# A change to a kernel

A Trainium2 kernel in raw Bass. Each change is traced through the code before it is run; then its result is given, and at the end why.

## The inputs

From the reference program:

~~~python
D_MODEL = 1024
BATCH = 1
SEQ = 512
DEPTH = 2
N_MIXERS = 2
N_SSD_LAYERS = (DEPTH + 1) // 2
N_DSA_LAYERS = DEPTH // 2
EPS = 1e-6
SSD_EXPAND = 2
SSD_D_INNER = SSD_EXPAND * D_MODEL
SSD_HEAD_DIM = 64
SSD_HEADS = SSD_D_INNER // SSD_HEAD_DIM
SSD_GROUPS = 8
SSD_HEADS_PER_GROUP = SSD_HEADS // SSD_GROUPS
SSD_STATE = 128
SSD_CONV = 4
SSD_CHUNK = 128
SSD_GN = SSD_GROUPS * SSD_STATE
SSD_CONV_DIM = SSD_D_INNER + 2 * SSD_GN
SSD_PROJ = SSD_D_INNER + SSD_CONV_DIM + SSD_HEADS
ATT_HEADS = 16
ATT_KV_HEADS = 4
ATT_Q_PER_KV = ATT_HEADS // ATT_KV_HEADS
ATT_HEAD_DIM = 64
IDX_HEADS = 8
IDX_HEAD_DIM = 64
TOPK_MAX = 256
Q_BLOCK = 128
DSA_Q_END = ATT_HEADS * ATT_HEAD_DIM
DSA_K_END = DSA_Q_END + ATT_KV_HEADS * ATT_HEAD_DIM
DSA_V_END = DSA_K_END + ATT_KV_HEADS * ATT_HEAD_DIM
DSA_QI_END = DSA_V_END + IDX_HEADS * IDX_HEAD_DIM
DSA_KI_END = DSA_QI_END + IDX_HEAD_DIM
DSA_PROJ = DSA_KI_END + IDX_HEADS
MOE_GROUPS = 4
MOE_EXPERTS_PER_GROUP = 4
MOE_TOPK = 2
~~~

The reference program's inputs, by name, type and shape:

~~~text
x: float32 [1, 512, 1024]
c: float32 [1, 1024]
ada_w: float32 [2, 1024, 6144]
ada_b: float32 [2, 6144]
norm_mix: float32 [2, 1024]
norm_ffn: float32 [2, 1024]
ssd_w_in: float32 [1, 1024, 6176]
ssd_conv_w: float32 [1, 4, 4096]
ssd_conv_b: float32 [1, 4096]
ssd_dt_bias: float32 [1, 32]
ssd_a_log: float32 [1, 32]
ssd_d: float32 [1, 32]
ssd_norm: float32 [1, 2048]
ssd_w_out: float32 [1, 2048, 1024]
dsa_w_in: float32 [1, 1024, 2120]
dsa_q_norm: float32 [1, 64]
dsa_k_norm: float32 [1, 64]
dsa_w_out: float32 [1, 1024, 1024]
moe_w_group: float32 [2, 1024, 4]
moe_b_group: float32 [2, 4]
moe_w_expert: float32 [2, 1024, 16]
moe_b_expert: float32 [2, 16]
moe_w1: float32 [2, 16, 1024, 256]
moe_w3: float32 [2, 16, 1024, 256]
moe_w2: float32 [2, 16, 256, 1024]
~~~

## The kernel

This version passes the check below. Parts that the changes do not touch are left out, as marked.

~~~python
from contextlib import ExitStack
import numpy as np
import concourse.bass as bass
from concourse import mybir
F32 = mybir.dt.float32
I32 = mybir.dt.int32
ALU = mybir.AluOpType
ACT = mybir.ActivationFunctionType
AX = mybir.AxisListType
P = 128
D = 1024
SEQ = 512
NT = SEQ // P
KD = D // P
# ... lines 15 to 17 left out
DI = 2048
G = 8
HEADS = 32
HD = 64
NS = 128
GC = DI // G
JH = HEADS // G
OFF_Z, OFF_X, OFF_B, OFF_C, OFF_DT = 0, DI, 2 * DI, 2 * DI + G * NS, 2 * DI + 2 * G * NS
CT = DI // P
CONV_TILES = (DI + 2 * G * NS) // P
# ... lines 28 to 36 left out
NE = NG * EG
# ... lines 38 to 40 left out
OVER = 2 * SEQ // (HALF + 1)
# ... lines 42 to 52 left out
BY_LAYER = ("pe_t", "t_ev0", "t_ev1", "pe_h", "a_mt", "d_hid", "pe_ht", "a_ht", "pe_o", "d_yo",
            *(f"y_stored_{i}" for i in range(2)), *(f"exp13_{s}" for s in range(6)), *(f"exp2_{s}" for s in range(6)))
# ... lines 55 to 61 stand in the diff
}
CREDIT = ("pe_df", "pe_st", "pe_yt", "d_bt", "a_ex", "a_yn", "a_ye", "d_skip", "d_cb", "d_w", "d_y", "d_st", "d_mu",
          "d_ad", "p_y")
def build(nc, t):
    with ExitStack() as ctx:
        def sb(name, shape, dt=F32):
            return ctx.enter_context(nc.sbuf_tensor(name, shape, dt))
        sems = {}
        def sem(name):
            if name.split(".")[0] not in BY_LAYER:
                name = name.split(".")[0]
            name = SECOND_LIFE.get(name, (name, 0))[0]
            if name not in sems:
                sems[name] = ctx.enter_context(nc.semaphore(name.replace(".", "_l")))
            return sems[name]
        def count(name, value):
            base, _, use = name.partition(".")
            if use and base in BY_LAYER:
                value = value + SECOND_LIFE.get(name, (name, 0))[1]
            elif use:
                value = value + (int(use) - (base == "x_up")) * PER_USE[base]
            return value + (base in CREDIT)
        def due(value):
            return not isinstance(value, int) or value > 0
# ... lines 86 to 95 left out
            return NP - 3 + ob // 2 + 1 if ob < 6 else NP + ob - 6 + 1
# ... lines 97 to 102 stand in the diff
        bank = [ctx.enter_context(nc.psum_tensor(f"bank{i}", [P, 512], F32)) for i in range(8)]
        xn_dram = [nc.dram_tensor(f"xn_rows{l}", (SEQ, D), F32, kind="Internal").ap() for l in range(2)]
        y_dram = nc.dram_tensor("slot_rows", (NB * P, D), F32, kind="Internal").ap()
        x = sb("x_res", [P, NT, D])
        xn = sb("xn", [P, NT, D])
# ... lines 108 to 114 stand in the diff
        fold = sb("fold", [P, 32])
        iota = sb("iota", [P, P])
        iota_b = sb("iota_b", [P, NB])
        row64 = sb("row64", [P, NE])
        over_base = sb("over_base", [P, NE])
# ... lines 120 to 122 left out
        cond = sb("cond", [P, KD])
        modcol = sb("modcol", [P, 12, KD])
        adab = sb("adab", [P, 12, KD])
        normw = sb("normw", [P, 4, KD])
        acol = sb("acol", [P, 4, KD])
# ... lines 128 to 151 left out
        hT = hT_flat.rearrange("p (k t) -> p k t", k=KD)
        cv = Carve()
        yT = cv(CT, SEQ)
        zs = [cv(NT, GC) for _ in range(2)]
        upad_at = cv.at
        upad = [cv(516) for _ in range(2)]
        cacc = [cv(SEQ) for _ in range(2)]
        th = [cv(SEQ) for _ in range(2)]
# ... lines 160 to 176 stand in the diff
        mv = Carve()
        xg = [mv(D) for _ in range(2)]
        xgT = [mv(KD, P) for _ in range(2)]
# ... lines 180 to 184 left out
        gatebc = mv(D)
# ... lines 186 to 195 left out
        tot, over, cumi, base2 = (mv(NE) for _ in range(4))
        past = mv(NT, NE)
        first, slf, rowf, blk = (mv(2, NT) for _ in range(4))
# ... lines 199 to 238 left out
        w2s = [s.rearrange("p (k n) -> p k n", k=2) for s in down_parts]
# ... lines 240 to 245 stand in the diff
        wqi = wts[:, 4096:8192].rearrange("p (k f) -> p k f", k=KD)
        wo_dsa = ada_buf.rearrange("p (c n) -> p c n", c=KD)
        w_in = t["ssd_w_in"][0].rearrange("(p k) n -> p k n", k=KD)
        ada_d = t["ada_w"].rearrange("l (p k) (j n) -> l j p k n", k=KD, j=6)
        dsa_in = t["dsa_w_in"][0].rearrange("(p k) n -> p k n", k=KD)
        def bc(ap, n):
            return ap.unsqueeze(2).broadcast_to([ap.shape[0], ap.shape[1], n])
        def rep(ap, n):
            return ap.unsqueeze(1).broadcast_to([ap.shape[0], n, ap.shape[1]])
# ... lines 255 to 263 left out
        def _(sp):
            def load_ada(i, buf, s):
                sp.dma_start(buf, ada_d[i // 6, i % 6]).then_inc(s, 16)
            def load_group(g, par):
                s = sem(f"group_w{par}")
                for dst, col, n in ((0, OFF_X, GC), (GC, OFF_B, NS), (GC + NS, OFF_C, NS), (GC + 2 * NS, OFF_Z, GC)):
                    sp.dma_start(gw[par][:, :, dst:dst + n], w_in[:, :, bass.DynSlice(g * n + col, n)]).then_inc(s, 16)
            sp.dma_start(x[:], t["x"][0].rearrange("(t p) d -> p t d", p=P)).then_inc(sem("x_in"), 16)
            for n in range(2):
                for q in range(4):
                    sp.dma_start(ada[n][:, 2 * q:2 * q + 2], ada_d[0, n][:, 2 * q:2 * q + 2]).then_inc(sem(f"ada_first{n}{q}"), 16)
            load_group(0, 0)
            load_group(1, 1)
            sp.wait_ge(sem("pe_ada"), 1)
            load_ada(2, ada[0], sem("ada_in"))
            def ssd_loads(g, par, last):
# ... lines 280 to 282 left out
                sp.wait_ge(sem("pe_ad"), g + 1)
# ... lines 284 to 294 left out
            for g in range(G):
# ... lines 296 to 303 left out
                if g == 0:
                    for n in range(0, OVER * P, SEQ):
                        rows = min(SEQ, OVER * P - n)
# ... lines 307 to 374 left out
        def _(pool):
            credit(pool, [n for n in CREDIT if n[0] == "p" and n[1] == "_"])
            def mask(tile, inside, fill, op, step):
                pool.memset(tile[:], inside)
                pool.drain()
                pool.affine_select(out=tile[:], in_=tile[:], compare_op=op, fill=fill, base=0,
# ... lines 381 to 387 stand in the diff
            pool.iota(iota[:], pattern=[[1, P]], base=0, channel_multiplier=0, allow_small_or_imprecise_dtypes=True)
# ... lines 389 to 398 left out
            def norm(i):
                pool.wait_ge(sem(f"n_sq.{i}"), count(f"n_sq.{i}", NT))
                pool.tensor_scalar(rstd[:, i], ssq[:, i], 1.0 / D, EPS, ALU.mult, ALU.add)
                pool.drain()
                pool.tensor_tensor(rstd[:, i], rstd[:, i], expo[:, 0:NT], ALU.pow).then_inc(sem(f"n_rs.{i}"), 1)
            norm(0)
            def params(gn, par):
# ... lines 406 to 429 stand in the diff
                        pool.wait_ge(sem("pe_st"), count("pe_st", g * (NT - 1) + j))
                    pool.tensor_tensor(xd.rearrange("p (h d) -> p h d", d=HD), xdt.rearrange("p (h d) -> p h d", d=HD),
                                       bc(dte[:, j, bass.DynSlice(g * JH, JH)], HD), ALU.mult).then_inc(sem("p_xd"), 1)
# ... lines 433 to 436 left out
                pool.tensor_tensor(yb, yb, zs[par][:, j], ALU.mult).then_inc(sem("p_y"), 1)
# ... lines 438 to 440 left out
                pool.tensor_tensor(yrs, yrs, expo[:, 0:1], ALU.pow).then_inc(sem("p_rs"), 1)
# ... lines 442 to 453 stand in the diff
            group(G - 2, 0, False)
            group(G - 1, 1, True)
            def moe(l):
                norm(1 + 2 * l)
# ... lines 458 to 460 left out
                def gather(b):
                    if due(2 * (b - 1)):
                        pool.wait_ge(sem(f"pe_t.{l}"), count(f"pe_t.{l}", 2 * (b - 1)))
                    pool.indirect_dma_start(xg[b % 2], None, xn_dram[l],
                                            bass.IndirectOffsetOnAxis(ap=idx[:, b:b + 1], axis=0)).then_inc(sem(f"gath{l}_{b % 2}"), 16)
# ... lines 466 to 494 left out
        def _(pe):
# ... lines 496 to 513 stand in the diff
            def gate(i, banks):
                for k in range(KD):
                    last = pe.matmul(bank[banks[k // 4]][:, (k % 4) * P:(k % 4 + 1) * P],
                                     modcol[:, 3 * i + 2, k:k + 1].broadcast_to([P, P]), ident[:], start=True, stop=True)
# ... lines 518 to 524 left out
            def narrow_sum(n, out, parts, cols):
                pe.wait_ge(sem("a_parts"), n)
                width = cols.stop - cols.start
                for tt in range(NT):
                    last = pe.matmul(out[:, tt * width:(tt + 1) * width], parts[:, tt * P:(tt + 1) * P], fold[:, cols],
# ... lines 530 to 545 stand in the diff
            def project_x(gn, par, j):
                n = gn * NT + j
# ... lines 548 to 552 left out
            def project_z(gn, par, j):
# ... lines 554 to 556 left out
                for k in range(KD):
                    last = mm(bank[2][:, 0:GC], hT[:, k, j * P:(j + 1) * P],
                              gw[par][:, k, 2 * GC:], k, KD)
                last.then_inc(sem("pe_z"), 1)
            def scan_in(g, par, j):
# ... lines 562 to 569 stand in the diff
                if due(g * (NT - 1) + j):
                    pe.wait_ge(sem("d_bt"), count("d_bt", g * (NT - 1) + j))
                for i in range(3 if j < NT - 1 else 2):
# ... lines 573 to 589 stand in the diff
                    pe.wait_ge(sem("d_y"), count("d_y", m))
# ... lines 591 to 599 left out
                if j < NT - 1:
                    pe.wait_ge(sem("p_xd"), g * (NT - 1) + j + 1)
                    pe.wait_ge(sem("d_bt"), count("d_bt", g * (NT - 1) + j + 1))
# ... lines 603 to 612 stand in the diff
            pe.wait_ge(sem("group_w0"), 64)
# ... lines 614 to 618 left out
            pe.matmul(bank[4][:, 0:P], upto[:], aa.rearrange("p c h -> p (c h)"), start=True, stop=True)
# ... lines 620 to 632 stand in the diff
                        project_x(g + 1, 1 - par, j)
                    elif j == 0:
# ... lines 635 to 652 stand in the diff
            def project(c, tt):
                for hh in range(2):
                    last = mm(bank[2 * tt + hh][:], yT[:, c, tt * P:(tt + 1) * P],
                              wo_ssd[(c // 2) % 2][:, c % 2, hh * 512:(hh + 1) * 512], c, CT)
# ... lines 657 to 669 left out
            def moe(l):
# ... lines 671 to 676 left out
                narrow_sum(2 + 2 * l, bank[4], rt_parts, slice(0, NG + NE)).then_inc(sem(f"pe_rt.{l}"), 1)
# ... lines 678 to 680 left out
                pe.matmul(bank[5][:, NT * NE:2 * NT * NE], ones[:], m2, start=True, stop=True).then_inc(sem(f"pe_rank.{l}"), 1)
# ... lines 682 to 685 left out
                def turn_rows(b):
                    par = b % 2
                    pe.wait_ge(sem(f"gath{l}_{par}"), 16 * (b // 2) + 16)
# ... lines 689 to 767 left out
                for first_ob in range(0, OVER, 5):
                    with filled(pe, filling, first_ob):
                        for ob in range(first_ob, first_ob + 5):
                            with filled(pe, filling, ob):
# ... lines 772 to 777 left out
                                        turn_rows(NP + ob + 2)
# ... lines 779 to 786 stand in the diff
            hT_ready(2)
# ... lines 788 to 790 left out
            for j in range(5):
# ... lines 792 to 797 left out
                if j == 1:
                    narrow_sum(3, bank[2], wi_parts, slice(32 - IH, 32)).then_inc(sem("pe_wi"), 1)
            pe.wait_ge(sem("a_qi"), 5)
            def index(tt):
# ... lines 802 to 804 left out
                for h in range(IH):
# ... lines 806 to 808 left out
                    rows = slice((h % 2) * HD, (h % 2 + 1) * HD)
# ... lines 810 to 844 left out
            def scores(u):
                tt, kv = u // 4, u % 4
                w = (tt + 1) * P
                for i in range(4):
                    h = 4 * kv + i
                    rows = slice((h % 2) * HD, (h % 2 + 1) * HD)
# ... lines 851 to 915 left out
        def _(act):
            credit(act, [n for n in CREDIT if n[0] == "a"])
            def copy(out, in_):
                return act.activation(out, in_, ACT.Copy)
            def squares(i):
                for tt in range(NT):
                    if i > 0:
                        act.wait_ge(sem("x_up"), (i - 1) * NT + tt + 1)
                    act.activation(xn[:, tt], x[:, tt], ACT.Square, accum_out=ssq[:, i, tt:tt + 1]).then_inc(sem(f"n_sq.{i}"), 1)
            def norm(i):
# ... lines 926 to 949 stand in the diff
            norm(0)
            parts_out(1, dt_parts, bank[5])
            act.wait_ge(sem("d_v"), 1)
            act.activation(s2, s2, ACT.Exp)
            act.activation(alog, alog, ACT.Exp).then_inc(sem("a_dt"), 1)
            def conv_in(gn, par, j):
                n = gn * NT + j
                if j == 0:
                    act.wait_ge(sem("p_gp"), gn + 1)
# ... lines 959 to 962 left out
                act.activation(cacc[j % 2], bank[j % 2][:], ACT.Identity, bias=gp[par][:, j, 4:5],
                               scale=gp[par][:, j, 3:4]).then_inc(sem("a_xe"), 1)
# ... lines 965 to 968 left out
            def z_tanh(gn, j):
# ... lines 970 to 973 left out
                act.activation(zt, bank[2][:, 0:GC], ACT.Tanh, scale=0.5).then_inc(sem("a_zt"), 1)
# ... lines 975 to 977 left out
            act.wait_ge(sem("d_cs"), 1)
            act.activation(ea, acs, ACT.Exp)
# ... lines 980 to 985 stand in the diff
            for j in range(2, NT):
# ... lines 987 to 1003 stand in the diff
                    act.activation(yn, yb, ACT.Square, scale=0.5 * GC ** -0.5, accum_out=yss).then_inc(sem("a_sq"), 1)
                    if not last:
                        z_tanh(g + 1, j)
# ... lines 1007 to 1024 stand in the diff
                act.wait_ge(sem(f"x_up.{i}"), count(f"x_up.{i}", NT))
# ... lines 1026 to 1032 left out
                act.wait_ge(sem(f"n_xn.{i}"), count(f"n_xn.{i}", NT))
                act.dma_start(xn_dram[l].rearrange("(t p) d -> p t d", p=P), xn[:]).then_inc(sem(f"xn_stored.{l}"), 16)
# ... lines 1035 to 1037 left out
                act.activation(gsh, gsh, ACT.Exp).then_inc(sem(f"a_r.{l}"), 1)
                act.wait_ge(sem(f"d_e.{l}"), count(f"d_e.{l}", 1))
                act.activation(g2, g2, ACT.Exp).then_inc(sem(f"a_r.{l}"), 1)
                def turned(b):
# ... lines 1042 to 1045 left out
                    for k in range(4):
                        act.activation(xgT[par][:, 4 + k, :], bank[1][:, k * P:(k + 1) * P], ACT.Identity,
                                       bias=modcol[:, 3 * i, 4 + k:5 + k], scale=acol[:, i, 4 + k:5 + k])
                    act.drain().then_inc(sem(f"t_ev1.{l}"), 1)
                def gate_tanh(b):
# ... lines 1051 to 1054 left out
                    act.activation(mth, bank[2 + par][:, 0:FH], ACT.Tanh, scale=0.5).then_inc(sem(f"a_mt.{l}"), 1)
                def hidden_turned(b):
# ... lines 1057 to 1059 left out
                    copy(hidT.rearrange("p a b -> p (a b)"), bank[4][:, 0:2 * P]).then_inc(sem(f"a_ht.{l}"), 1)
# ... lines 1061 to 1108 left out
            def turned_qk(tt):
                for gi in (0, 1, 2):
# ... lines 1111 to 1113 left out
                    act.activation(dst, bank[6 + n % 2][:].rearrange("p (a b) -> p a b", b=P), ACT.Copy,
                                   scale=qkw[:, gi // 2:gi // 2 + 1]).then_inc(sem("qk_ev"), 1)
# ... lines 1116 to 1147 left out
            def rinv_out(u):
# ... lines 1149 to 1152 left out
                copy(rbc, bank[4 + n % 2][:]).then_inc(sem("a_pt"), 1)
# ... lines 1154 to 1163 left out
        def _(dve):
# ... lines 1165 to 1168 left out
            def ts_(out, a, s1_, s2_, op0, op1=ALU.bypass):
                if s2_ is None:
                    dve.tensor_scalar(out, a, s1_, None, op0)
                else:
                    dve.tensor_scalar(out, a, s1_, s2_, op0, op1)
                dve.drain()
# ... lines 1175 to 1179 left out
            def ada_sum(buf, chunks, out=None):
                for k in chunks:
                    if k == 0:
                        ins = dve.tensor_scalar(buf[:, 0], buf[:, 0], cond[:, 0:1], None, ALU.mult)
                    else:
                        ins = stt(out if k == KD - 1 and out is not None else buf[:, 0], buf[:, k], cond[:, k:k + 1],
                                  buf[:, 0], ALU.mult, ALU.add)
# ... lines 1187 to 1194 stand in the diff
                    dve.tensor_scalar(xn[:, tt], x[:, tt], rstd[:, i, tt:tt + 1], None, ALU.mult).then_inc(sem(f"n_xn.{i}"), 1)
                if i == 0:
                    first_pieces()
                dve.drain()
                stt(acol[:, i], modcol[:, 3 * i + 1], 1.0, normw[:, i], ALU.add, ALU.mult).then_inc(sem(f"n_col.{i}"), 1)
# ... lines 1200 to 1206 stand in the diff
                    dve.wait_ge(sem(f"pe_gate.{i}"), count(f"pe_gate.{i}", hh + 1))
# ... lines 1208 to 1232 stand in the diff
            ts_(s3, s1, -1.0, None, ALU.mult)
            dve.tensor_tensor(s2, s1, s3, ALU.min).then_inc(sem("d_v"), 1)
            ts_(s1, s1, 0.0, None, ALU.max)
# ... lines 1236 to 1248 left out
            stt(aa, dt, -1.0, rep(alog, NT), ALU.mult, ALU.mult).then_inc(sem("d_a"), 1)
            dve.wait_ge(sem("pe_cs"), 1)
# ... lines 1251 to 1256 left out
            dve.drain().then_inc(sem("d_cs"), 1)
            dve.wait_ge(sem("a_dec"), 1)
            dve.drain().then_inc(sem("d_dt"), 1)
            def conv(gn, par, j):
                n = gn * NT + j
                dve.wait_ge(sem("a_xe"), n + 1)
                for k in range(3):
                    ins = stt(cacc[j % 2], upad[j % 2][:, k:k + SEQ], gp[par][:, j, k:k + 1], cacc[j % 2], ALU.mult, ALU.add)
                    if k < 2:
                        dve.drain()
                ins.then_inc(sem("d_cv"), 1)
# ... lines 1268 to 1271 left out
            def z_silu(gn, par, j):
                n = gn * NT + j
                dve.wait_ge(sem("a_zt"), n + 1)
                stt(zs[par][:, j], zt, 1.0, bank[2][:, 0:GC], ALU.add, ALU.mult).then_inc(sem("d_zs"), 1)
            for j in range(NT):
                conv(0, 0, j)
                z_silu(0, 0, j)
# ... lines 1279 to 1285 stand in the diff
                    dve.wait_ge(sem("pe_xt"), m + 1)
                    dve.tensor_tensor(heads(xdt), heads(bank[3][:, 0:GC]), bc(dt[:, j, hs], HD), ALU.mult).then_inc(sem("d_xdt"), 1)
                    if due(m):
                        dve.wait_ge(sem("p_y"), count("p_y", m))
                    dve.tensor_tensor(heads(skip), heads(bank[3][:, 0:GC]), bc(dsk[:, hs], HD), ALU.mult).then_inc(sem("d_skip"), 1)
# ... lines 1291 to 1295 left out
                    dve.tensor_tensor(cbm, bank[5][:, 0:P], upto[:], ALU.mult).then_inc(sem("d_cb"), 1)
# ... lines 1297 to 1302 stand in the diff
                    if j == 0:
                        dve.tensor_copy(yb, bank[6][:, 0:GC]).then_inc(sem("d_y"), 1)
                    else:
                        dve.tensor_tensor(heads(yb), heads(bank[6][:, GC:2 * GC]), bc(ea[:, j, hs], HD), ALU.mult)
                        dve.drain()
                        dve.tensor_tensor(yb, yb, bank[6][:, 0:GC], ALU.add).then_inc(sem("d_y"), 1)
                    if j == 0:
                        dve.wait_ge(sem("pe_st"), count("pe_st", g * (NT - 1) + j + 1))
                        dve.tensor_copy(state, bank[7][:, 0:GC]).then_inc(sem("d_st"), 1)
                    elif j < NT - 1:
# ... lines 1313 to 1315 left out
                        dve.tensor_tensor(state, state, bank[7][:, 0:GC], ALU.add).then_inc(sem("d_st"), 1)
                    if not last:
                        conv(g + 1, 1 - par, j)
                        z_silu(g + 1, 1 - par, j)
# ... lines 1320 to 1340 stand in the diff
                ada_sum(ada[0], range(KD), late_sum[n]).then_inc(sem("d_late"), 1)
            for tt in range(NT):
                dve.wait_ge(sem("pe_wo"), CT // 2 - 2 + tt + 1)
# ... lines 1344 to 1347 left out
                dve.tensor_tensor(x[:, tt], x[:, tt], xn[:, tt], ALU.add).then_inc(sem("x_up.1"), 1)
            def onehot(dst, vals, mx):
# ... lines 1350 to 1353 left out
                tt_(dst, cand, bc(g3, 4), ALU.is_equal)
            def moe(l):
# ... lines 1356 to 1363 stand in the diff
                dve.wait_ge(sem(f"rt_in.{l}"), count(f"rt_in.{l}", 80))
                tt_(lg, bank[4][:, 0:80].rearrange("p (t e) -> p t e", e=20), rep(rtb, NT), ALU.add)
                onehot(goh, lg[:, :, 0:NG], mx1)
                dve.tensor_tensor(gsh, lg[:, :, 0:NG], bc(mx1, 4), ALU.subtract).then_inc(sem(f"d_g.{l}"), 1)
                by_group = [P, NT, NG, EG]
                group = goh.unsqueeze(3).broadcast_to(by_group)
# ... lines 1370 to 1545 left out
            def mask_scores(u):
# ... lines 1547 to 1550 left out
                for i in range(4):
                    dve.wait_ge(sem("pe_s"), 4 * u + i + 1)
                    dve.tensor_tensor_reduce(out=Sm[u % 2][:, i, 0:w], in0=bank[i][:, 0:w], in1=sel[:, tt, 0:w],
                                             scale=HD ** -0.5, scalar=-3e38, op0=ALU.add, op1=ALU.max,
# ... lines 1555 to 1567 left out
            def output(tt, hh):
# ... lines 1569 to 1572 left out
                ins = dve.tensor_tensor(x[:, tt, half], x[:, tt, half], xo[hh], ALU.add)
# ... lines 1574 to 1606 left out
~~~

## The check

Each version is built for the chip and then run in the instruction-level simulator with its race detector on. The run must end, and the outputs must be finite and agree with the reference within bounds. A version can fail by a data race, a semaphore race, a deadlock, NaN or inf, wrong values, a read of memory that it has not written, or a refusal by the build. The simulator fills memory that was never written with NaN and refuses most reads of bytes that still belong to an earlier tile.

## Change 1, to the kernel above

~~~diff
--- before.py
+++ after.py
@@ -55,7 +55,7 @@
 SECOND_LIFE = {
     **{f"exp13_{s}.1": (f"ada_first0{s}", 16) for s in range(4)}, "exp13_4.1": ("ada_first10", 16), "exp13_5.1": ("ada_first11", 16),
     "exp2_0.1": ("group_w0", 16 * G * 2), "exp2_1.1": ("group_w1", 16 * G * 2), "exp2_2.1": ("wo_in0", 64), "exp2_3.1": ("wo_in1", 64),
-    "exp2_4.1": ("ada_first12", 16), "exp2_5.1": ("ada_first13", 16), "y_stored_0.1": ("c_in", 16), "y_stored_1.1": ("par_in", 160),
+    "exp2_4.1": ("ada_first12", 16), "exp2_5.1": ("ada_first13", 16), "y_stored_0.1": ("c_in", 64), "y_stored_1.1": ("par_in", 112),
     "pe_t.1": ("pe_x", G * NT), "t_ev0.1": ("d_cv", G * NT), "t_ev1.1": ("a_xe", G * NT), "pe_h.1": ("pe_y", G * NT),
     "a_mt.1": ("a_th", G * NT), "d_hid.1": ("d_zs", G * NT), "pe_ht.1": ("pe_xt", G * NT), "a_ht.1": ("a_zt", G * NT),
     "pe_o.1": ("pe_cb", G * NT), "d_yo.1": ("d_xdt", G * NT),
@@ -97,6 +97,8 @@
         def over_use(ob):
             s = over_slot(ob)
             return sum(1 for p in range(NP) if p % 3 == s // 2) + sum(1 for o in range(ob) if over_slot(o) == s)
+        def norm_bank(i, k):
+            return bank[k % 2] if i > 0 else bank[k % 6]
         def credit(eng, names):
             for name in names:
                 eng.sem_inc(sem(name), 1)
@@ -108,7 +110,6 @@
         wts = sb("wts", [P, 4 * EXPERT_SLOT])
         ident = sb("ident", [P, P])
         upto = sb("upto", [P, P])
-        after = sb("after", [P, P])
         before = sb("before", [P, P])
         causal = sb("causal", [P, P])
         ones = sb("ones", [P, P])
@@ -160,17 +161,21 @@
         xdt, skip, xd, yb, yn, zt, state = (cv(GC) for _ in range(7))
         decay, wmat = cv(JH, P), cv(JH, P)
         btok, cbm = cv(P), cv(P)
-        tria = [cv(JH, P) for _ in range(2)]
+        falls = cv(JH, P)
         dtw = xd.rearrange("p (k h) -> p k h", h=HEADS)
         s1, s2 = (v.rearrange("p (t h) -> p t h", h=HEADS) for v in (btok, cbm))
         dt, aa, acs, ea, dte, s3 = (cv(NT, HEADS) for _ in range(6))
         dtb, alog, dsk = cv(HEADS), cv(HEADS), cv(HEADS)
         dt_parts = cacc[1]
         prow, brow = th[0][:, 0:P], th[1][:, 0:P]
+        ada_col = cv(KD)
         cwT = cv(5, CONV_TILES)
         nwT = cv(CT)
         gp = [cv(4, 5) for _ in range(2)]
         gn_w = [cv(2) for _ in range(2)]
+        gacs = [cv(NT, JH) for _ in range(2)]
+        acsT = cv(P)
+        gsel = [cv(NT) for _ in range(2)]
         yss, yrs = cv(1), cv(1)
         gatebc0 = zs[0].rearrange("p a b -> p (a b)")
         xbcT = [xn_flat[:, i * 2048:(i + 1) * 2048].rearrange("p (a b) -> p a b", b=SEQ) for i in range(2)]
@@ -240,6 +245,8 @@
         gw = [s.rearrange("p (k f) -> p k f", k=KD) for s in slot[0:2]]
         wo_ssd = [hT_flat[:, i * 2048:(i + 1) * 2048].rearrange("p (c n) -> p c n", c=2) for i in range(2)]
         ada = [ada_buf.rearrange("p (k n) -> p k n", k=KD), yT.rearrange("p c t -> p (c t)").rearrange("p (k n) -> p k n", k=KD)]
+        small_rows = zs[1].rearrange("p a b -> p (a b)")[0:16, :]
+        ada_pick = cv(GC)
         late_sum = [zs[1].rearrange("p a b -> p (a b)"), work[:, upad_at:upad_at + D]]
         wq = [ada_buf[:, i * 4096:(i + 1) * 4096].rearrange("p (k f) -> p k f", k=KD) for i in range(2)]
         wkv = wts[:, 0:4096].rearrange("p (k f) -> p k f", k=KD)
@@ -381,7 +388,6 @@
                                    pattern=[[-step, P]], channel_multiplier=step)
             mask(ident, 0.0, 1.0, ALU.not_equal, 1)
             mask(upto, 1.0, 0.0, ALU.is_ge, -1)
-            mask(after, 1.0, 0.0, ALU.is_gt, 1)
             mask(before, 1.0, 0.0, ALU.is_gt, -1)
             mask(causal, 0.0, NEG, ALU.is_ge, 1)
             pool.memset(ones[:], 1.0)
@@ -406,24 +412,21 @@
                 pool.tensor_copy(gp[par][:, 0:2, :], cwT[:, :, bass.DynSlice(gn * 2, 2)].rearrange("p a c -> p c a"))
                 pool.tensor_copy(gp[par][:, 2:3, :], cwT[:, :, bass.DynSlice(gn + CT, 1)].rearrange("p a c -> p c a"))
                 pool.tensor_copy(gp[par][:, 3:4, :], cwT[:, :, bass.DynSlice(gn + CT + G, 1)].rearrange("p a c -> p c a"))
+                pool.drain().then_inc(sem("p_gp"), 1)
+            def norm_weights(gn, par):
                 pool.tensor_copy(gn_w[par], nwT[:, bass.DynSlice(gn * 2, 2)])
-                pool.drain().then_inc(sem("p_gp"), 1)
-            def triangle(g, j, m):
-                if due(m - 1):
-                    pool.wait_ge(sem("pe_df"), count("pe_df", m - 1))
-                pool.tensor_tensor(tria[j % 2], rep(upto[:], JH), bc(aa[:, j, bass.DynSlice(g * JH, JH)], P),
-                                   ALU.mult).then_inc(sem("p_tri"), 1)
+                pool.drain()
+            def group_sums(gn, par):
+                pool.tensor_copy(gsel[par].unsqueeze(2), fold[:].rearrange("p (c g) -> p c g", g=G)[:, :, bass.DynSlice(gn, 1)])
+                pool.tensor_copy(gacs[par], acs[:, :, bass.DynSlice(gn * JH, JH)])
+                pool.drain().then_inc(sem("p_gacs"), 1)
             pool.wait_ge(sem("d_par"), 1)
             params(0, 0)
+            norm_weights(0, 0)
             pool.wait_ge(sem("d_dt"), 1)
-            triangle(0, 0, 0)
+            group_sums(0, 0)
             def step(g, j, par, last):
                 m = g * NT + j
-                if not (last and j == NT - 1):
-                    if j < NT - 1:
-                        triangle(g, j + 1, m + 1)
-                    else:
-                        triangle(g + 1, 0, m + 1)
                 if j < NT - 1:
                     pool.wait_ge(sem("d_xdt"), m + 1)
                     if due(g * (NT - 1) + j):
@@ -442,12 +445,15 @@
             def group(g, par, last):
                 if not last:
                     if due(g * NT):
-                        pool.wait_ge(sem("a_ye"), count("a_ye", g * NT))
-                    if due(g * NT):
                         pool.wait_ge(sem("d_mu"), count("d_mu", g * NT))
                     params(g + 1, 1 - par)
                 for j in range(NT):
                     step(g, j, par, last)
+                    if j == 2 and not last:
+                        if due(g * NT):
+                            pool.wait_ge(sem("a_ye"), count("a_ye", g * NT))
+                        norm_weights(g + 1, 1 - par)
+                        group_sums(g + 1, 1 - par)
             with pool.Fori(0, G // 2 - 1) as i:
                 group(i * 2, 0, False)
                 group(i * 2 + 1, 1, False)
@@ -496,18 +502,32 @@
             credit(pe, [n for n in CREDIT if n[:2] == "pe"])
             def mm(out, lhsT, rhs, k, n):
                 return pe.matmul(out, lhsT, rhs, start=(k == 0), stop=(k == n - 1))
-            def ada_columns(rows, at=0):
+            def ada_total(rows, at):
+                for q in range(4):
+                    quarter = slice(32 * q, 32 * q + 32)
+                    last = pe.matmul(bank[7][quarter, at:at + GC], ones[:, 0:32], rows[:, q * GC:(q + 1) * GC], start=True, stop=True)
+                return last
+            def ada_product(n, buf):
                 for k in range(KD):
-                    last = pe.matmul(bank[7][:, GC + at + k:GC + at + k + 1], rows[:, k:D:KD], ones[:, 0:1], start=True, stop=True)
-                return last
+                    if k % 2 == 0:
+                        pe.wait_ge(sem(f"ada_first{n}{k // 2}"), 16)
+                    for q in range(4):
+                        quarter = slice(32 * q, 32 * q + 32)
+                        last = mm(bank[7][quarter, n * GC:(n + 1) * GC], cond[:, k:k + 1].broadcast_to([P, 32]),
+                                  buf[:, k, q * GC:(q + 1) * GC], k, KD)
+                last.then_inc(sem("pe_ada"), 1)
+            def turn_x(i, chunks):
+                for k in chunks:
+                    if i > 0 and k >= 2:
+                        pe.wait_ge(sem(f"n_ev{k % 2}.{i}"), count(f"n_ev{k % 2}.{i}", k // 2))
+                    if i == 0 and k >= 6:
+                        pe.wait_ge(sem(f"n_ev{k % 2}.{i}"), 1)
+                    for tt in range(NT):
+                        last = pe.transpose(norm_bank(i, k)[:, tt * P:(tt + 1) * P], xn[:, tt, k:D:KD], ident[:])
+                    last.then_inc(sem(f"n_tr.{i}"), 1)
             def norm(i):
                 pe.wait_ge(sem(f"n_xn.{i}"), count(f"n_xn.{i}", NT))
-                for k in range(KD):
-                    if k >= 2:
-                        pe.wait_ge(sem(f"n_ev{k % 2}.{i}"), count(f"n_ev{k % 2}.{i}", k // 2))
-                    for tt in range(NT):
-                        last = pe.transpose(bank[k % 2][:, tt * P:(tt + 1) * P], xn[:, tt, k:D:KD], ident[:])
-                    last.then_inc(sem(f"n_tr.{i}"), 1)
+                turn_x(i, range(KD))
             def hT_ready(i):
                 pe.wait_ge(sem(f"n_ev0.{i}"), count(f"n_ev0.{i}", KD // 2))
                 pe.wait_ge(sem(f"n_ev1.{i}"), count(f"n_ev1.{i}", KD // 2))
@@ -530,16 +550,21 @@
                                      start=True, stop=True)
                 return last
             pe.wait_ge(sem("consts"), 1)
-            pe.wait_ge(sem("par_in"), 160)
-            pe.transpose(bank[2][:, 0:P], prow, ident[:])
-            pe.transpose(bank[2][:, P:P + CONV_TILES + CT], brow[0:CONV_TILES + CT, :],
+            pe.wait_ge(sem("c_in"), 64)
+            for k in range(KD):
+                last = pe.transpose(bank[6][:, 16 * k:16 * k + 16], small_rows[:, k:D:KD], ident[0:16, 0:16])
+            last.then_inc(sem("pe_par"), 1)
+            pe.wait_ge(sem("a_c"), 1)
+            pe.wait_ge(sem("d_cond"), 1)
+            ada_product(0, ada[0])
+            pe.wait_ge(sem("n_xn.0"), NT)
+            turn_x(0, range(6))
+            ada_product(1, ada[1])
+            turn_x(0, (6, 7))
+            pe.wait_ge(sem("par_in"), 112)
+            pe.transpose(bank[6][:, P:2 * P], prow, ident[:])
+            pe.transpose(bank[6][:, 2 * P:2 * P + CONV_TILES + CT], brow[0:CONV_TILES + CT, :],
                          ident[0:CONV_TILES + CT, 0:CONV_TILES + CT]).then_inc(sem("pe_par"), 1)
-            pe.wait_ge(sem("d_first"), 1)
-            ada_columns(ada[0][:, 0]).then_inc(sem("pe_ada"), 1)
-            pe.wait_ge(sem("d_first"), 2)
-            pe.wait_ge(sem("d_ada"), 1)
-            ada_columns(ada[1][:, 0]).then_inc(sem("pe_ada"), 1)
-            norm(0)
             hT_ready(0)
             narrow(bank[5], dtw)
             narrow_sum(1, bank[3], dt_parts, slice(0, HEADS)).then_inc(sem("pe_dt"), 1)
@@ -562,8 +587,6 @@
                 m = g * NT + j
                 if j == 0:
                     pe.wait_ge(sem("d_mu"), count("d_mu", g * NT + NT))
-                    if due(g):
-                        pe.wait_ge(sem("d_ad"), count("d_ad", g))
                 cols = slice(j * P, (j + 1) * P)
                 if due(m):
                     pe.wait_ge(sem("d_skip"), count("d_skip", m))
@@ -573,17 +596,20 @@
                     last = pe.transpose(bank[3][:, i * P:(i + 1) * P], xbcT[par][:, i, cols], ident[:])
                 last.then_inc(sem("pe_xt"), 1)
                 if due(m):
+                    pe.wait_ge(sem("a_ex"), count("a_ex", m))
+                if due(m - 1):
+                    pe.wait_ge(sem("a_ye"), count("a_ye", m - 1))
+                if j == 0:
+                    pe.wait_ge(sem("p_gacs"), g + 1)
+                for h in range(JH):
+                    rows = slice(32 * h, 32 * h + 32)
+                    last = pe.matmul(bank[4][:, h * P:(h + 1) * P], gsel[par][rows, j:j + 1].broadcast_to([32, P]),
+                                     acsT[rows, :], start=True, stop=True)
+                last.then_inc(sem("pe_df"), 1)
+                if due(m):
                     pe.wait_ge(sem("d_cb"), count("d_cb", m))
                 pe.matmul(bank[5][:, 0:P], xbcT[par][:, 2, cols], xbcT[par][:, 3, cols], start=True, stop=True
                           ).then_inc(sem("pe_cb"), 1)
-                pe.wait_ge(sem("p_tri"), m + 1)
-                if due(m):
-                    pe.wait_ge(sem("a_ex"), count("a_ex", m))
-                turned_ys = m if j == 0 else m - 1
-                if due(turned_ys):
-                    pe.wait_ge(sem("a_ye"), count("a_ye", turned_ys))
-                pe.matmul(bank[4][:], after[:], tria[j % 2].rearrange("p h l -> p (h l)"), start=True, stop=True
-                          ).then_inc(sem("pe_df"), 1)
             def scan_out(g, par, j):
                 m = g * NT + j
                 if due(m):
@@ -603,10 +629,10 @@
                     if due(g * (NT - 1) + j):
                         pe.wait_ge(sem("d_st"), count("d_st", g * (NT - 1) + j))
                     pe.matmul(bank[7][:, 0:GC], btok, xd, start=True, stop=True).then_inc(sem("pe_st"), 1)
-            def turn_y(g, j):
+            def turn_y(g, j, over=True):
                 m = g * NT + j
                 pe.wait_ge(sem("a_yn"), count("a_yn", m + 1))
-                pe.wait_ge(sem("a_ex"), count("a_ex", m + (2 if j < NT - 1 else 1)))
+                pe.wait_ge(sem("a_ex"), count("a_ex", m + (2 if over else 1)))
                 for i in range(2):
                     last = pe.transpose(bank[4][:, i * P:(i + 1) * P], yn[:, i * P:(i + 1) * P], ident[:])
                 last.then_inc(sem("pe_yt"), 1)
@@ -620,13 +646,22 @@
             pe.matmul(bank[4][:, P:2 * P], ones[:], aa.rearrange("p c h -> p (c h)"), start=True, stop=True
                       ).then_inc(sem("pe_cs"), 1)
             project_z(0, 0, 1)
+            pe.wait_ge(sem("d_cs"), 1)
+            for h in range(JH):
+                last = pe.matmul(bank[4][32 * h:32 * h + 32, 2 * P:3 * P], acs.rearrange("p c (g h) -> p h c g", h=JH)[:, h],
+                                 ident[:], start=True, stop=True)
+            last.then_inc(sem("pe_cs"), 1)
             for j in range(2, NT):
                 project_x(0, 0, j)
                 project_z(0, 0, j)
             pe.wait_ge(sem("d_dt"), 1)
-            def group(g, par, last, even):
+            pe.wait_ge(sem("a_cs"), 1)
+            def group(g, par, first, last, even):
                 for j in range(NT):
                     scan_in(g, par, j)
+                    if j == 0 and not first:
+                        pe.wait_ge(sem("d_ps"), g)
+                        ada_total(ada[0][:, 0], GC).then_inc(sem("pe_ad"), 1)
                     if not last:
                         if j == 0:
                             pe.wait_ge(sem(f"group_w{1 - par}"), even * 64 + (64 if par == 0 else 128))
@@ -635,18 +670,21 @@
                         gate(0, (0, 1))
                     if j > 0:
                         turn_y(g, j - 1)
+                    elif not first:
+                        turn_y(g - 1, NT - 1)
+                        pe.wait_ge(sem("d_ad"), count("d_ad", g))
                     scan_out(g, par, j)
                     if not last:
                         project_z(g + 1, 1 - par, j)
-                pe.wait_ge(sem("d_ps"), g + 1)
-                ada_columns(ada[0][:, 0]).then_inc(sem("pe_ad"), 1)
-                turn_y(g, NT - 1)
             pe.wait_ge(sem("d_ada"), 2)
+            group(0, 0, True, False, 0)
             with pe.Fori(0, G // 2 - 1) as i:
-                group(i * 2, 0, False, i)
-                group(i * 2 + 1, 1, False, i)
-            group(G - 2, 0, False, G // 2 - 1)
-            group(G - 1, 1, True, G // 2 - 1)
+                group(i * 2 + 1, 1, False, False, i)
+                group(i * 2 + 2, 0, False, False, i + 1)
+            group(G - 1, 1, False, True, G // 2 - 1)
+            pe.wait_ge(sem("d_ps"), G)
+            ada_total(ada[0][:, 0], GC).then_inc(sem("pe_ad"), 1)
+            turn_y(G - 1, NT - 1, False)
             pe.wait_ge(sem("a_ye"), count("a_ye", G * NT))
             pe.wait_ge(sem("d_ad"), count("d_ad", G))
             pe.wait_ge(sem("d_gate.0"), count("d_gate.0", 2))
@@ -779,8 +817,8 @@
                                 down_over(ob)
             pe.wait_ge(sem("x_up.1"), count("x_up.1", NT))
             pe.wait_ge(sem("d_late"), 2)
-            ada_columns(late_sum[0])
-            ada_columns(late_sum[1], KD).then_inc(sem("pe_ada"), 1)
+            ada_total(late_sum[0], 0)
+            ada_total(late_sum[1], GC).then_inc(sem("pe_ada"), 1)
             moe(0)
             gate(2, (2, 3))
             norm(2)
@@ -926,24 +964,24 @@
                 act.wait_ge(sem(f"n_col.{i}"), count(f"n_col.{i}", 1))
                 for k in range(1, KD, 2):
                     act.wait_ge(sem(f"n_tr.{i}"), count(f"n_tr.{i}", k + 1))
-                    act.activation(hT[:, k, :], bank[1][:], ACT.Identity, bias=modcol[:, 3 * i, k:k + 1],
+                    act.activation(hT[:, k, :], norm_bank(i, k)[:], ACT.Identity, bias=modcol[:, 3 * i, k:k + 1],
                                    scale=acol[:, i, k:k + 1]).then_inc(sem(f"n_ev1.{i}"), 1)
             def parts_out(n, parts, parts_bank):
                 act.wait_ge(sem("pe_parts"), n)
                 copy(parts, parts_bank[:]).then_inc(sem("a_parts"), 1)
             act.dma_start(ccol[:], t["c"][0].rearrange("(p k) -> p k", k=KD)).then_inc(sem("c_in"), 16)
+            act.dma_start(small_rows[0:12, :], t["ada_b"].rearrange("l (j n) -> (l j) n", j=6)).then_inc(sem("c_in"), 16)
+            act.dma_start(small_rows[12:16:2, :], t["norm_mix"]).then_inc(sem("c_in"), 16)
+            act.dma_start(small_rows[13:16:2, :], t["norm_ffn"]).then_inc(sem("c_in"), 16)
             s = sem("par_in")
-            act.dma_start(dtw, w_in[:, :, OFF_DT:OFF_DT + HEADS]).then_inc(s, 16)
-            act.dma_start(adab[:], t["ada_b"].rearrange("l (j p k) -> p (l j) k", j=6, k=KD)).then_inc(s, 16)
-            act.dma_start(normw[:, 0:4:2], t["norm_mix"].rearrange("l (p k) -> p l k", k=KD)).then_inc(s, 16)
-            act.dma_start(normw[:, 1:4:2], t["norm_ffn"].rearrange("l (p k) -> p l k", k=KD)).then_inc(s, 16)
+            act.dma_start(prow, t["ssd_conv_w"][0].rearrange("a (c p) -> (a c) p", p=P)).then_inc(s, 16)
+            act.dma_start(brow[0:CONV_TILES, :], t["ssd_conv_b"][0].rearrange("(c p) -> c p", p=P)).then_inc(s, 16)
+            act.dma_start(brow[CONV_TILES:CONV_TILES + CT, :], t["ssd_norm"][0].rearrange("(c p) -> c p", p=P)).then_inc(s, 16)
             act.dma_start(dtb, row_bc(t["ssd_dt_bias"][0], HEADS)).then_inc(s, 16)
             act.dma_start(alog, row_bc(t["ssd_a_log"][0], HEADS)).then_inc(s, 16)
             act.dma_start(dsk, row_bc(t["ssd_d"][0], HEADS)).then_inc(s, 16)
-            act.dma_start(prow, t["ssd_conv_w"][0].rearrange("a (c p) -> (a c) p", p=P)).then_inc(s, 16)
-            act.dma_start(brow[0:CONV_TILES, :], t["ssd_conv_b"][0].rearrange("(c p) -> c p", p=P)).then_inc(s, 16)
-            act.dma_start(brow[CONV_TILES:CONV_TILES + CT, :], t["ssd_norm"][0].rearrange("(c p) -> c p", p=P)).then_inc(s, 16)
-            act.wait_ge(sem("c_in"), 16)
+            act.dma_start(dtw, w_in[:, :, OFF_DT:OFF_DT + HEADS]).then_inc(s, 16)
+            act.wait_ge(sem("c_in"), 64)
             act.activation(cond[:], ccol[:], ACT.Tanh, scale=0.5).then_inc(sem("a_c"), 1)
             act.wait_ge(sem("x_in"), 16)
             squares(0)
@@ -980,6 +1018,8 @@
             act.activation(dte, dte, ACT.Exp)
             act.activation(s3, s3, ACT.Exp)
             act.drain().then_inc(sem("a_dec"), 1)
+            act.wait_ge(sem("pe_cs"), 2)
+            copy(acsT, bank[4][:, 2 * P:3 * P]).then_inc(sem("a_cs"), 1)
             conv_tanh(0, 0)
             z_tanh(0, 1)
             conv_tanh(0, 1)
@@ -987,17 +1027,24 @@
                 conv_in(0, 0, j)
                 z_tanh(0, j)
                 conv_tanh(0, j)
-            def group(g, par, last):
+            def group(g, par, first, last):
                 for j in range(NT):
                     m = g * NT + j
+                    if j == 0:
+                        act.wait_ge(sem("p_gacs"), g + 1)
                     act.wait_ge(sem("pe_df"), count("pe_df", m + 1))
+                    for h in range(JH):
+                        act.activation(falls[:, h, :], bank[4][:, h * P:(h + 1) * P], ACT.Relu, bias=gacs[par][:, j, h:h + 1], scale=-1.0)
+                    act.drain()
                     if due(m):
                         act.wait_ge(sem("d_w"), count("d_w", m))
-                    act.activation(decay.rearrange("p h l -> p (h l)"), bank[4][:], ACT.Exp).then_inc(sem("a_ex"), 1)
+                    act.activation(decay, falls, ACT.Exp, scale=-1.0).then_inc(sem("a_ex"), 1)
                     if not last:
                         conv_in(g + 1, 1 - par, j)
                     if j > 0:
                         y_out(g, par, j - 1)
+                    elif not first:
+                        y_out(g - 1, 1 - par, NT - 1)
                     act.wait_ge(sem("p_y"), count("p_y", m + 1))
                     if due(m):
                         act.wait_ge(sem("pe_yt"), count("pe_yt", m))
@@ -1007,18 +1054,18 @@
                         conv_tanh(g + 1, j)
                     act.wait_ge(sem("p_rs"), m + 1)
                     act.activation(yn, yb, ACT.Copy, scale=yrs).then_inc(sem("a_yn"), 1)
-                y_out(g, par, NT - 1)
             def y_out(g, par, j):
                 act.wait_ge(sem("pe_yt"), count("pe_yt", g * NT + j + 1))
                 for i in range(2):
                     act.activation(yT[:, bass.DynSlice(g * 2 + i, 1), j * P:(j + 1) * P],
                                    bank[4][:, i * P:(i + 1) * P].unsqueeze(1), ACT.Copy, scale=gn_w[par][:, i:i + 1])
                 act.drain().then_inc(sem("a_ye"), 1)
+            group(0, 0, True, False)
             with act.Fori(0, G // 2 - 1) as i:
-                group(i * 2, 0, False)
-                group(i * 2 + 1, 1, False)
-            group(G - 2, 0, False)
-            group(G - 1, 1, True)
+                group(i * 2 + 1, 1, False, False)
+                group(i * 2 + 2, 0, False, False)
+            group(G - 1, 1, False, True)
+            y_out(G - 1, 1, NT - 1)
             def moe(l):
                 i = 1 + 2 * l
                 squares(i)
@@ -1187,8 +1234,13 @@
                     if k < KD - 1:
                         dve.drain()
                 return ins
-            def ada_out(i, at=0):
-                return dve.tensor_tensor(modcol[:, i, :], bank[7][:, GC + at:GC + at + KD], adab[:, i, :], ALU.add)
+            def ada_out(i, at, pick, col):
+                dve.tensor_tensor(pick.rearrange("p (r k) -> p r k", k=KD), bank[7][:, at:at + GC].rearrange("p (r k) -> p r k", k=KD),
+                                  bc(fold[:], KD), ALU.mult)
+                dve.drain()
+                dve.tensor_reduce(col, pick.rearrange("p (r k) -> p k r", k=KD), AX.X, ALU.add)
+                dve.drain()
+                return dve.tensor_tensor(modcol[:, i, :], col, adab[:, i, :], ALU.add)
             def norm(i):
                 dve.wait_ge(sem(f"n_rs.{i}"), count(f"n_rs.{i}", 1))
                 for tt in range(NT):
@@ -1200,7 +1252,7 @@
                 dve.drain()
                 for k in range(0, KD, 2):
                     dve.wait_ge(sem(f"n_tr.{i}"), count(f"n_tr.{i}", k + 1))
-                    dve.tensor_scalar(hT[:, k, :], bank[0][:], acol[:, i, k:k + 1], modcol[:, 3 * i, k:k + 1],
+                    dve.tensor_scalar(hT[:, k, :], norm_bank(i, k)[:], acol[:, i, k:k + 1], modcol[:, 3 * i, k:k + 1],
                                       ALU.mult, ALU.add).then_inc(sem(f"n_ev0.{i}"), 1)
             def gate(i, banks, dst):
                 for hh in range(2):
@@ -1208,25 +1260,26 @@
                     dve.tensor_copy(dst.rearrange("p (q k) -> p k q", k=KD)[:, 4 * hh:4 * hh + 4, :],
                                     bank[banks[hh]][:].rearrange("p (k q) -> p k q", k=4)).then_inc(sem(f"d_gate.{i}"), 1)
             def first_pieces():
+                dve.wait_ge(sem("pe_par"), 1)
+                rows = bank[6][:, 0:P].rearrange("p (k i) -> p i k", i=16)
+                dve.tensor_copy(adab[:], rows[:, 0:12, :])
+                dve.tensor_copy(normw[:], rows[:, 12:16, :])
+                dve.drain()
+                dve.wait_ge(sem("pe_ada"), 2)
                 for n in range(2):
-                    for q in range(4):
-                        dve.wait_ge(sem(f"ada_first{n}{q}"), 16)
-                        ins = ada_sum(ada[n], range(2 * q, 2 * q + 2))
-                    ins.then_inc(sem("d_first"), 1)
-                dve.wait_ge(sem("par_in"), 160)
-                for n in range(2):
-                    dve.wait_ge(sem("pe_ada"), n + 1)
-                    ada_out(n).then_inc(sem("d_ada"), 1)
+                    ada_out(n, n * GC, ada_pick, ada_col).then_inc(sem("d_ada"), 1)
+                    dve.drain()
             dve.wait_ge(sem("consts"), 1)
             red(fold[:], ident[:].rearrange("p (g e) -> p e g", e=32), ALU.add)
             dve.wait_ge(sem("a_c"), 1)
             stt(cond[:], cond[:], 1.0, ccol[:], ALU.add, ALU.mult)
             dve.drain()
-            ts_(cond[:], cond[:], 0.5, None, ALU.mult)
+            dve.tensor_scalar(cond[:], cond[:], 0.5, None, ALU.mult).then_inc(sem("d_cond"), 1)
+            dve.drain()
             norm(0)
-            dve.wait_ge(sem("pe_par"), 1)
-            dve.tensor_scalar(cwT.rearrange("p a c -> p (a c)"), bank[2][:, 0:160], 0.5, None, ALU.mult)
-            dve.tensor_scalar(nwT, bank[2][:, 160:160 + CT], 0.5, None, ALU.mult)
+            dve.wait_ge(sem("pe_par"), 2)
+            dve.tensor_scalar(cwT.rearrange("p a c -> p (a c)"), bank[6][:, P:P + 160], 0.5, None, ALU.mult)
+            dve.tensor_scalar(nwT, bank[6][:, P + 160:P + 160 + CT], 0.5, None, ALU.mult)
             dve.drain().then_inc(sem("d_par"), 1)
             dve.wait_ge(sem("pe_dt"), 1)
             tt_(s1, bank[3][:, 0:P].rearrange("p (c h) -> p c h", h=HEADS), rep(dtb, NT), ALU.add)
@@ -1279,7 +1332,16 @@
                 conv_silu(0, 0, j)
             def heads(ap):
                 return ap.rearrange("p (h d) -> p h d", d=HD)
-            def group(g, par, last):
+            def ada_picked(gn):
+                dve.wait_ge(sem("pe_ad"), gn + 1)
+                dve.tensor_tensor(ada_pick.rearrange("p (r k) -> p r k", k=KD), bank[7][:, GC:2 * GC].rearrange("p (r k) -> p r k", k=KD),
+                                  bc(fold[:], KD), ALU.mult)
+                dve.drain()
+                dve.tensor_reduce(ada_col, ada_pick.rearrange("p (r k) -> p k r", k=KD), AX.X, ALU.add)
+                dve.drain()
+                dve.tensor_tensor(modcol[:, bass.DynSlice(gn + 2, 1), :], ada_col.unsqueeze(1),
+                                  adab[:, bass.DynSlice(gn + 2, 1), :], ALU.add).then_inc(sem("d_ad"), 1)
+            def group(g, par, first, last):
                 hs = bass.DynSlice(g * JH, JH)
                 for j in range(NT):
                     m = g * NT + j
@@ -1297,6 +1359,8 @@
                     dve.drain()
                     dve.wait_ge(sem("a_ex"), count("a_ex", m + 1))
                     dve.tensor_tensor(wmat, decay, rep(cbm, JH), ALU.mult).then_inc(sem("d_w"), 1)
+                    if j == 0 and not first:
+                        ada_picked(g - 1)
                     dve.wait_ge(sem("pe_y"), m + 1)
                     if due(m):
                         dve.wait_ge(sem("a_yn"), count("a_yn", m))
@@ -1320,21 +1384,19 @@
                         conv_silu(g + 1, 1 - par, j)
                     elif j == 0:
                         gate(0, (0, 1), gatebc0)
-                    if j == 0:
+                    if j == 1:
                         dve.wait_ge(sem("ada_in"), g * 16 + 16)
                         ada_sum(ada[0], range(0, 3))
-                    if j == 1:
+                    if j == 2:
                         ada_sum(ada[0], range(3, 6))
-                    if j == 2:
+                    if j == 3:
                         ada_sum(ada[0], range(6, KD)).then_inc(sem("d_ps"), 1)
-                dve.wait_ge(sem("pe_ad"), g + 1)
-                dve.tensor_tensor(modcol[:, bass.DynSlice(g + 2, 1), :], bank[7][:, GC:GC + KD].unsqueeze(1),
-                                  adab[:, bass.DynSlice(g + 2, 1), :], ALU.add).then_inc(sem("d_ad"), 1)
+            group(0, 0, True, False)
             with dve.Fori(0, G // 2 - 1) as i:
-                group(i * 2, 0, False)
-                group(i * 2 + 1, 1, False)
-            group(G - 2, 0, False)
-            group(G - 1, 1, True)
+                group(i * 2 + 1, 1, False, False)
+                group(i * 2 + 2, 0, False, False)
+            group(G - 1, 1, False, True)
+            ada_picked(G - 1)
             dve.wait_ge(sem("p_y"), count("p_y", G * NT))
             for n in range(2):
                 dve.wait_ge(sem("ada_in"), 16 * (G + 1 + n))
@@ -1356,8 +1418,10 @@
                 i = 1 + 2 * l
                 if l == 0:
                     dve.wait_ge(sem("pe_ada"), 3)
-                    ada_out(10)
-                    ada_out(11, KD)
+                    ada_out(10, 0, gatebc[:, 0:GC], gatebc[:, GC:GC + KD])
+                    dve.drain()
+                    ada_out(11, GC, gatebc[:, 0:GC], gatebc[:, GC:GC + KD])
+                    dve.drain()
                 gate(i, (2, 3), gatebc)
                 norm(i)
                 dve.wait_ge(sem(f"pe_rt.{l}"), count(f"pe_rt.{l}", 1))
~~~

### Trace

1. Hunks in order.
- `SECOND_LIFE`: `c_in` offset 16→64, `par_in` 160→112.
- `norm_bank`: norm 0 uses banks 0..5.
- `after` and `tria` go. New carves: `falls`, `ada_col`, `gacs`, `acsT`, `gsel`, `ada_pick`. `small_rows` aliases `zs[1]`.
- Pool: `triangle` goes; `norm_weights` and `group_sums` (`p_gacs`) are new; the `a_ye` wait moves to j == 2.
- PE: `ada_total`, `ada_product` (bank 7), `turn_x`; new prologue on bank 6.
- `scan_in`: the `d_ad` wait leaves; four K=32 matmuls write bank 4.
- `turn_y(over)`; four `acs` matmuls into bank 4 columns 256..383; group 0 is peeled.
- ACT: DMAs regrouped, `acsT` copy, Relu then Exp, `y_out` deferred.
- DVE: `ada_out` with pick, `first_pieces`, `d_cond`, `ada_picked`, ada sums one step later, moe scratch in `gatebc`.

2. DMA counts. `c_in` takes 4 DMAs, 64; `par_in` takes 7, 112. Every printed wait uses the full total and the offsets agree. The `row_bc` loads and `dtw` sit before `pe.wait_ge(sem("par_in"), 112)`, which precedes `narrow`.

3. Semaphores. `d_cond`, `a_cs`, `p_gacs` are added; `p_tri` and `d_first` go, a net gain of one. The new carves add about 512+8+32+128+8+256 words and `tria` frees 1024, with `after` freeing 128 more. Space does not grow.

4. Prologue deadlock? PE runs `ada_product(0)`, `turn_x(0, range(6))`, `ada_product(1)`, then k=6 waits `n_ev0.0 >= 1` and k=7 waits `n_ev1.0 >= 1`. DVE needs `pe_ada >= 2` in `first_pieces`, given before k=6, then `n_col`, then `n_tr >= 1`. No cycle forms. k=6 reuses bank 0, read at k=0; k=7 reuses bank 1, read at k=1. Both waits match.

5. `ada[0]` reload. SP waits `pe_ada >= 1`, incremented on the last matmul of `ada_product(0)`, now the only reader of that piece. Matmuls complete in program order by the Trainium skill, "TensorE: Matmul & The Clock Gate", so the reload follows every read.

6. `ada_product` groups. The four groups lie in different quadrants of bank 7, so each `start` clears only its own bits. Product 1 clears product 0's bits after that group ended; data stays. DVE reads bank 7 after `pe_ada >= 2`. The pick: partition 32q+r reads column 8r+k of quarter q, which is element 256q+8r+k = 8p+k. That matches the `(p k)` layout, and `fold[p, e]` is 1 at e = p mod 32.

7. Bank 6. DVE copies `rows` from columns 0..127; PE later transposes `prow` into the same bank. PE's wait `n_ev0.0 >= 1` follows DVE's copies and their `drain`, so the two do not meet. PE reads `ident` after `consts`. `small_rows` is read before `z_silu(1)` writes `zs[1]`, through `pe_par`.

8. Prologue bank 4. The `acs` matmuls wait `d_cs >= 1`, a drain after DVE's reads. They are column tiles, which may share a bank. ACT copies after `pe_cs >= 2`; PE waits `a_cs`. The stationary view `[:, h]` has dims c (step 32), g (step 4); 8×4 = 32, so it merges into one step-4 run of 32 columns. Row 32h+8c+g holds `acs` of chunk c, head 4g+h. `gsel[p, c] = fold[p, 8c+g]` selects exactly that row. Then `falls = relu(acs[p] - acs[l])` and `decay = exp(-falls)`, finite; `cbm` carries the `upto` mask.

9. The new `scan_in` matmuls. `rows = slice(32 * h, 32 * h + 32)` slices both `gsel[par][rows, ...]` and `acsT[rows, :]`. For h = 0..3 the operands start at partitions 0, 32, 64, 96 with K=32: four different row tiles. The outputs `bank[4][:, h * P:(h + 1) * P]` are columns 0..127, 128..255, 256..383, 384..511, on all 128 partitions of one bank, so every quadrant of bank 4 is written by all four. Does anything separate them? The loop holds no wait and no drain; only `last.then_inc(sem("pe_df"), 1)` follows. The Trainium skill, "TensorE: Matmul & The Clock Gate", states that matmuls in distinct row groups run concurrently, starting about 4 ns apart. The Trainium skill, "PSUM — Partial Sum Buffer", states that different row tiles must not access one bank at once, that software must synchronise them, and that such writes raise the collision error from 4 fp32 columns up. Here each writes 128 columns. Completion in program order does not remove the overlap. This is a bank conflict, present at m = 0 and at every later step. The removed `after`×`tria` matmul was a single K=128 write and had none.

10. Bank 4 across engines. At m, PE waits `a_ex` through m-1 and `a_ye` through m-2. At m=4: `turn_y(0, 2)` was in step 3, `y_out` of m=2 is waited; `turn_y(0, 3)` comes after and waits `a_ex` for m+2 = 5 Exps, including step 4's, which follows the Relus and their drain. At the end `over=False` waits 32 Exps, all that exist. `y_out` of m-1 is waited by `scan_in(m+1)`. These close.

11. Bank 7 in the loop. `ada_total(ada[0][:, 0], GC)` at (g, 0) writes columns 256..511 with no `d_st` wait of its own. DVE last reads bank 7 at (g-1, 2); `d_ps >= g` fires at (g-1, 3), later on DVE and behind the drains of `ada_sum`. `ada_picked(g-1)` then reads; PE waits `d_ad` count g+1, credit plus g increments, before `scan_out` writes `pe_st`. Deadlock? `ada_picked` needs `pe_ad >= g`, issued before PE's wait. `turn_y(g-1, 3)` needs `a_ex` of step (g,0), which needs `d_w` of the step before. No cycle. SP's reload waits `pe_ad >= g+1`, now at (g+1, 0); DVE needs it at j == 1. Lines 280 to 303 are left out.

12. Pool buffers. `norm_weights(g+1)` at j == 2 waits `a_ye` through 4g `y_out`s, so the last reader of `gn_w[1-par]`, done in ACT's (g,0), is covered; that wait also follows ACT's `gacs[1-par]` reads. PE's `gsel[1-par]` reads precede `pe_df`, then `a_ex`, then that `a_ye`. ACT and PE wait `p_gacs >= g+1`. For `params`, the dropped `a_ye` wait leaves `d_mu`, whose increment is left out; `conv_in(g)` reads precede it through `a_xe`.

13. `group_w` values. Group 0 waits `group_w1 >= 64`; group 1 (i=0) `group_w0 >= 128`; group 2 (even=1) `group_w1 >= 128`; group 6 (even=3) 256. All match the load order.

14. `falls`. The Relus of step m+1 overwrite what the Exp of step m read, on ACT; PE's `a_ex` wait before `pe_df` orders them. Moe scratch: drains separate `ada_out` from the `gate` copy into `gatebc`.

15. Weighing. Counts, layouts and cross-engine waits close on printed lines. Lesser risks are a refusal of tiles at partition 96 or of the strided stationary view, which the printed lines do not decide. The one fault certain on every schedule is step 9: four row-tile matmuls into bank 4 with nothing between them, first met in `scan_in(0, 0, 0)`. The forecast is a PSUM bank conflict.

Verdict before the run: it fails with a data race (chance of passing: 36 in 100).

### Result

The version failed with a data race.

~~~text
PsumBankConflict: PSUM bank conflict (core 0): PE WRITE(bank4) and the earlier PE WRITE(bank4) both use PSUM bank 4, partitions 0-31, and nothing orders them: the earlier instruction is PE instruction #192 and engine PE is only synchronized with PE instructions through #188. PSUM collision: two Tensor Engine matmuls from different row tiles (stationary operands at SBUF partitions 0 and 32, tiling mode 32x128) write the same PSUM bank quadrant (partitions 0-127 and 0-127) without ordering. The PE array runs different row tiles of one tiling mode concurrently; on trn2 this is NRT error 1004 (PSUM_COLLISION) at 4 or more fp32 columns per matmul and silently wrong sums at 1-2 columns.
Prior Instruction I-2250 :  PE Matmult wait:S[p_gacs]>=1 out=[dt.float32@bank4_set:[[512, 128], [1, 128]]] in=[dt.float32@work_set+18028:[[18944, 32], [1, 128]], dt.float32@work_set+18156:[[18944, 32], [0, 128]]] start_tensor_calc=True stop_tensor_calc=True tile_size=(32, 128) tile_position=(0, 0) 
Current Instruction I-2251 :  PE Matmult out=[dt.float32@bank4_set+128:[[512, 128], [1, 128]]] in=[dt.float32@work_set+624236:[[18944, 32], [1, 128]], dt.float32@work_set+624364:[[18944, 32], [0, 128]]] start_tensor_calc=True stop_tensor_calc=True tile_size=(32, 128) tile_position=(32, 0) 
~~~

## Trying a fix

Step 9 found it: PE instructions I-2250 and I-2251 are the `h = 0` and `h = 1` matmuls of `scan_in`, stationary at SBUF partitions 0 and 32, tiling mode 32x128, both on `bank4`. Each needs all 128 rows, with a one-hot stationary column per `j` and `h`.

~~~diff
--- before.py
+++ after.py
@@ -176,5 +176,5 @@
         gacs = [cv(NT, JH) for _ in range(2)]
         acsT = cv(P)
-        gsel = [cv(NT) for _ in range(2)]
+        gsel = [cv(JH * NT) for _ in range(2)]
         yss, yrs = cv(1), cv(1)
         gatebc0 = zs[0].rearrange("p a b -> p (a b)")
@@ -418,5 +418,5 @@
                 pool.drain()
             def group_sums(gn, par):
-                pool.tensor_copy(gsel[par].unsqueeze(2), fold[:].rearrange("p (c g) -> p c g", g=G)[:, :, bass.DynSlice(gn, 1)])
+                pool.tensor_copy(gsel[par].unsqueeze(2), ident[:].rearrange("p (r g) -> p r g", g=G)[:, :, bass.DynSlice(gn, 1)])
                 pool.tensor_copy(gacs[par], acs[:, :, bass.DynSlice(gn * JH, JH)])
                 pool.drain().then_inc(sem("p_gacs"), 1)
@@ -603,7 +603,7 @@
                     pe.wait_ge(sem("p_gacs"), g + 1)
                 for h in range(JH):
-                    rows = slice(32 * h, 32 * h + 32)
-                    last = pe.matmul(bank[4][:, h * P:(h + 1) * P], gsel[par][rows, j:j + 1].broadcast_to([32, P]),
-                                     acsT[rows, :], start=True, stop=True)
+                    col = h * NT + j
+                    last = pe.matmul(bank[4][:, h * P:(h + 1) * P], gsel[par][:, col:col + 1].broadcast_to([P, P]),
+                                     acsT, start=True, stop=True)
                 last.then_inc(sem("pe_df"), 1)
                 if due(m):
~~~

Column `4h + j` of `gsel` is `ident` column `32h + 8j + g`, so one `acsT` row is selected over all 128 partitions and the four matmuls share one row tile; queue order then suffices. The other `acsT` rows are written and meet zeros. `gsel` grows by 24 words, while the change had shrunk the carves by 80, so space should hold. The main risk is a later fault in the loop or in left-out lines that this stop hid. Chance of passing: 73 in 100.

The patched version passed the check.

The run confirms that one row tile shared by all four matmuls cures the conflict in the simulator; the patched version was not run on a chip. Each matmul now contracts over 128 rows instead of 32, and each `gsel` buffer takes 16 columns instead of 4. The printed lines show no second place to mend. "Each needs all 128 rows" is too strong: the product needs 32, and ordering the four matmuls would also remove the conflict.

## Why change 1 failed

The rule: matmuls in different row tiles of one tiling mode must not write one PSUM bank quadrant without ordering. The message and the Trainium skill, "PSUM — Partial Sum Buffer", agree. Before the change a single K=128 matmul, `after` against `tria`, wrote bank 4 here, so no second row tile existed.

A chip would be affected too: each matmul writes 128 columns, and the message gives error 1004 from 4 columns up.

The trace in hindsight. Step 9 decided it, and it holds. Step 12 names the wrong group for `params`. By the wait in `scan_in`, where `g * NT + NT` stands for group g being ready, Pool's wait for `g * NT` reaches only through group g-1, so it does not cover the `conv_in(g)` reads. It need not: `params(g + 1, 1 - par)` overwrites the buffer that `conv_in(g - 1)` read, and those reads are covered if the left-out increment comes once per `conv_silu`. The conclusion of that step is not changed by this.

The results settle part of step 15's doubts: the build refused neither the tiles at partition 96 nor the strided `acs` view, and the simulator reported nothing before `scan_in(0, 0, 0)`. No second fault was named; the column-tile `acs` matmuls of step 8 and, apart from the `gsel` copy and the h loop, the lines of steps 10 to 14 stand in the patched version, a simulator result only.

Resting on left-out lines, among others: step 11 (SP's `ada[0]` reload and its `ada_in` counts) and step 12 (the `d_mu` increment), both admitted; step 8 took the drain before `d_cs` as covering DVE's bank 4 reads, which are not printed.

To carry over. When a change places matmuls in different row tiles of one tiling mode, for instance by slicing the operands' partitions into K=32 pieces, check whether two of them write the same PSUM bank and quadrant with nothing ordering them. Disjoint columns and TensorE program order do not separate them.
